# A change to a kernel

A Trainium2 kernel in raw Bass for eight cores. Each change is traced through the code before it is run; then its result is given, and at the end why.

## The inputs

From the reference program:

~~~python
D_MODEL = 1024
BATCH = 16
SEQ = 2048
DEPTH = 4
N_MIXERS = 3
D_FF = 4 * D_MODEL
N_GROUPS = 4
GROUP_DIM = D_MODEL // N_GROUPS
POOL_WINDOWS = (2, 4, 8, 16)
CONV_WIDTH = 31
CONV_PAD = CONV_WIDTH // 2
D_CONV = D_MODEL
NORM_EPS = 1e-6
LN_EPS = 1e-5
RES_SCALE = (2 * DEPTH) ** -0.5
kernel_name = 'hybrid_pool_conv_fourier_encoder'
def setup_inputs(seed: int = 0) -> dict:
    key = jax.random.key(seed)
    keys = iter(jax.random.split(key, 64))
    f32 = jnp.float32
    def dense(shape, fan_in, scale=1.0):
        return jax.random.normal(next(keys), shape, f32) * (scale * fan_in ** -0.5)
    def gain(n):
        return 1.0 + 0.02 * jax.random.normal(next(keys), (n,), f32)
    def bias(n):
        return 0.02 * jax.random.normal(next(keys), (n,), f32)
    inp = {'x': jax.random.normal(next(keys), (BATCH, SEQ, D_MODEL), f32)}
    def mlp_params(i):
        inp[f'l{i}_norm_mlp'] = gain(D_MODEL)
        inp[f'l{i}_mlp_up'] = dense((D_MODEL, D_FF), D_MODEL)
        inp[f'l{i}_mlp_down'] = dense((D_FF, D_MODEL), D_FF, RES_SCALE)
    def pool_params(i):
        inp[f'l{i}_norm_mix'] = gain(D_MODEL)
        inp[f'l{i}_pool_w_in'] = dense((D_MODEL, D_MODEL), D_MODEL)
        inp[f'l{i}_pool_w_group'] = dense((N_GROUPS, GROUP_DIM, GROUP_DIM), GROUP_DIM)
        inp[f'l{i}_pool_scale'] = gain(D_MODEL)
        inp[f'l{i}_pool_w_out'] = dense((D_MODEL, D_MODEL), D_MODEL, RES_SCALE)
        mlp_params(i)
    def conv_params(i):
        inp[f'l{i}_norm_mix'] = gain(D_MODEL)
        inp[f'l{i}_conv_w_in'] = dense((D_MODEL, 2 * D_CONV), D_MODEL)
        inp[f'l{i}_conv_dw'] = dense((CONV_WIDTH, D_CONV), CONV_WIDTH)
        inp[f'l{i}_conv_dw_bias'] = bias(D_CONV)
        inp[f'l{i}_conv_ln_g'] = gain(D_CONV)
        inp[f'l{i}_conv_ln_b'] = bias(D_CONV)
        inp[f'l{i}_conv_w_out'] = dense((D_CONV, D_MODEL), D_CONV, RES_SCALE)
        mlp_params(i)
    def fourier_params(i):
        inp[f'l{i}_norm_mix'] = gain(D_MODEL)
        inp[f'l{i}_fourier_w_in'] = dense((D_MODEL, D_MODEL), D_MODEL)
        inp[f'l{i}_fourier_w_out'] = dense((D_MODEL, D_MODEL), D_MODEL, RES_SCALE)
        mlp_params(i)
    pool_params(0)
    conv_params(1)
    fourier_params(2)
    pool_params(3)
    inp['final_norm'] = gain(D_MODEL)
    return inp
~~~

## The kernel

This version passes the check below. Parts that the changes do not touch are left out, as marked.

~~~python
import math
import contextlib
import numpy as np
import ml_dtypes
import concourse.bass as bass
import concourse.mybir as mybir
from concourse.bass_utils import run_bass_kernel_spmd
F32 = mybir.dt.float32
BF16 = mybir.dt.bfloat16
AF = mybir.ActivationFunctionType
ALU = mybir.AluOpType
POOL_WINDOWS = (2, 4, 8, 16)
KINDS = ("pool", "conv", "four", "pool")
CONV_W = 31
CONV_PAD = 15
NPE = 24
NORM_EPS = 1e-6
LN_EPS = 1e-5
TT = 512
S = 2048
D = 1024
FF = 4096
DC = D // 128
NT = S // TT
DG = 256
GC = 2
TC = S // 128
SL = 512
FCS = SL // 128
NSLAB = FF // SL
H2 = TC // 2
NCOL = DG + 2
ARENA = 220160
SEMS = ("const", "xin0", "xin1", "xin2", "xin3", "out0", "out1", "w0", "w1", "wx", "t0", "t1",
        "grp", "sq", "hm", "ln", "r", "evict", "part", "h", "xadd", "v", "dve")
def vec_layout():
    lay, off = {}, 0
    def put(name, n):
        nonlocal off
        lay[name] = off
        off += n
    for li, kind in enumerate(KINDS):
# ... lines 43 to 55 left out
def weight_shapes():
    out = {}
    for li, kind in enumerate(KINDS):
        if kind == "pool":
            out[f"l{li}_pool_w_in"] = (D, D)
            out[f"l{li}_pool_w_group"] = (4, DG, DG)
            out[f"l{li}_pool_w_out"] = (D, D)
        elif kind == "conv":
            out[f"l{li}_conv_w_in"] = (D, 2 * D)
            out[f"l{li}_conv_w_out"] = (D, D)
        else:
            out[f"l{li}_fourier_w_in"] = (D, D)
            out[f"l{li}_fourier_w_out_perm"] = (D, D)
            out[f"l{li}_fourier_w_out_x"] = (128, D)
        out[f"l{li}_mlp_up"] = (D, FF)
        out[f"l{li}_mlp_down"] = (FF, D)
    return out
def al(x, a=256):
    return (x + a - 1) // a * a
def tile(j):
    return slice(j * TT, (j + 1) * TT)
class Rot:
    def __init__(self, items):
        self.items = list(items)
        self.i = 0
    def next(self):
        v = self.items[self.i % len(self.items)]
        self.i += 1
        return v
class Kit:
    def __init__(self, nc, known, nseq):
        self.nc = nc
        self.nseq = nseq
        self.known = known
        self.value = {}
        self.total = dict.fromkeys(SEMS, 0)
        self.bank_of = {}
        self.holder = {}
    def tick(self, sem, *keys, by=1):
        self.total[sem] += by
        for key in keys:
            self.value[key] = (sem, self.total[sem])
        return self.sem[sem], by
    def at(self, *key):
        sem, n = self.known.get(key, ("const", 1))
        return self.sem[sem], n
    def bank(self, *key):
        return self.ps[:, self.known.get(("bank",) + key, 0), :]
    def take(self, kind, b, key):
        before = self.holder.get((kind, b))
        self.holder[kind, b] = key
        self.value[(kind,) + key] = b
        return before
    def which(self, kind, *key):
        return self.known.get((kind,) + key, 0)
    def view(self, off, dtype, dims):
# ... lines 112 to 124 left out
        return ap
    def vcol(self, name, c=0, n=1):
        o = self.vlay[name] + c
        return self.VEC[:, o:o + n]
    def lay_out(self):
# ... lines 130 to 145 left out
        H = 65536
        self.H_OFF = H
        self.H = v(H, BF16, (DC, S))
        F = 98304
        self.FLEX = F
        rt = F + 16384
        self.RT = [v(rt + i * TT * 4, F32, (TT,)) for i in range(NT)]
        self.SQT = v(rt + NT * TT * 4, BF16, (DC, TT))
        oo = rt + NT * TT * 4 + DC * TT * 2
        self.O = [v(oo + i * DC * TT * 4, F32, (DC, TT)) for i in range(2)]
        self.A = [v(F + i * FCS * TT * 2, BF16, (FCS, TT)) for i in range(2)]
        to = F + 2 * FCS * TT * 2
        self.TR = [v(to + i * TT * 4, F32, (TT,)) for i in range(3)]
        L = S + 16
        self.L = L
        o = F
        self.UB = []
        for _i in range(2):
            self.UB.append(v(o, F32, (L,))); o = al(o + L * 4)
        self.PT = v(o, F32, (L,)); o = al(o + L * 4)
        self.E1 = v(o, F32, (8,)); o = al(o + 32)
        self.PB = []
        for _i in range(2):
            self.PB.append(v(o, BF16, (GC, S))); o += GC * S * 2
        self.Y = v(o, BF16, (DC, S)); o += DC * S * 2
        assert o <= self.W_OFF
        VL = S + 2 * CONV_PAD
        hb, vb = DC * S * 2, VL * 2
        cend = H + DC * S * 4
        self.V = [v(H + hb + c * vb if c < DC - 1 else cend, BF16, (VL,)) for c in range(DC)]
# ... lines 176 to 179 left out
        for _i in range(2):
# ... lines 181 to 183 left out
        LT = [v(ln + i * TT * 4, F32, (TT,)) for i in range(10)]; ln += 10 * TT * 4
# ... lines 185 to 193 left out
        for _i in range(2):
            self.FD.append(v(o, BF16, (DC, TT))); o += DC * TT * 2
        self.F9 = []
        for _i in range(2):
# ... lines 198 to 201 left out
        assert o <= self.W_OFF, (o, self.W_OFF)
    def slab(self, n, *dims, off=0):
        return self.view(self.W_OFF + (n % 2) * self.WSLOT + off, BF16, dims)
def plan(nseq):
    number = {}
    for s in range(nseq):
        for li, kind in enumerate(KINDS):
            if kind == "pool":
                for g in range(4):
                    number["pin", s, li, g] = len(number)
            elif kind == "conv":
                for c in range(DC):
                    number["cin", s, li, c] = len(number)
            else:
                number["fin", s, li] = len(number)
            number["wout", s, li] = len(number)
            for b in range(NSLAB):
                number["mlp", s, li, b] = len(number)
    return number
def pe_group(k, e, key, b):
    before = k.take("bank", b, key)
    if before is not None:
        e.wait_ge(*k.at("free", *before))
    return k.ps[:, b, :]
def pe_stats(k, e, n, j, late):
    bank = pe_group(k, e, ("st", n, j), k.rot_s.next())
    for c in range(DC):
        e.wait_ge(*k.at("sq", n, j, c))
        ins = e.matmul(bank, k.ONES, k.SQT[:, c, :] if late else k.H[:, c, tile(j)],
                       start=c == 0, stop=c == DC - 1)
    ins.then_inc(*k.tick("grp", ("st", n, j)))
def pe_h(k, e, n, j, c):
    e.wait_ge(*k.at("h", n, j, c))
def pe_project(k, e, s, li, j, src, rhs):
    w = k.slab(k.num["wout", s, li], DC, D)
    if j == 0:
        e.wait_ge(*k.at("w", k.num["wout", s, li]))
    for oc in range(DC):
        key = ("po", s, li, j, oc)
        bank = pe_group(k, e, key, k.rot_a.next())
        for kc in range(DC):
            if oc == 0:
                e.wait_ge(*k.at(src, s, li, j, kc))
            ins = e.matmul(bank, w[:, kc, oc * 128:(oc + 1) * 128], rhs(kc), start=kc == 0, stop=kc == DC - 1)
        ins.then_inc(*k.tick("grp", key, ("wdone", k.num["wout", s, li])))
def pe_pool(k, e, s, li):
    n = (s, 2 * li)
    def u_tile(ci, j):
        g, oc = divmod(ci, GC)
        num = k.num["pin", s, li, g]
        w = k.slab(num, DC, DG)
        e.wait_ge(*k.at("w", num))
        key = ("pa", s, li, ci, j)
        bank = pe_group(k, e, key, k.rot_a.next())
        for kc in range(DC):
            if ci < 2:
                pe_h(k, e, n, j, kc)
            ins = e.matmul(bank, w[:, kc, oc * 128:(oc + 1) * 128], k.H[:, kc, tile(j)],
                           start=kc == 0, stop=kc == DC - 1)
        ins.then_inc(*k.tick("grp", key))
    def group_out(g):
        w = k.slab(k.num["pin", s, li, g], GC, DG, off=DC * DG * 2)
        for oc in range(GC):
            for j in range(NT):
                key = ("pc", s, li, g, oc, j)
                bank = pe_group(k, e, key, k.rot_a.next())
                for kc in range(GC):
                    e.wait_ge(*k.at("p", s, li, g * GC + kc))
                    ins = e.matmul(bank, w[:, kc, oc * 128:(oc + 1) * 128], k.PB[g % 2][:, kc, tile(j)],
                                   start=kc == 0, stop=kc == GC - 1)
                ins.then_inc(*k.tick("grp", key, ("wdone", k.num["pin", s, li, g])))
    for j in range(NT - 1):
        u_tile(0, j)
    pe_stats(k, e, n, NT - 1, False)
    for j in range(NT - 1):
        u_tile(1, j)
    u_tile(0, NT - 1)
    u_tile(1, NT - 1)
    for ci in range(DC):
        if ci % GC == GC - 1:
            group_out(ci // GC)
        if ci + 2 < DC:
            for j in range(NT):
                u_tile(ci + 2, j)
    for j in range(NT):
        pe_project(k, e, s, li, j, "y", lambda kc: k.Y[:, kc, tile(j)])
        if j:
            pe_stats(k, e, (s, 2 * li + 1), j - 1, True)
def pe_conv(k, e, s, li):
    n = (s, 2 * li)
    def glu(c, tiles):
        num = k.num["cin", s, li, c]
        wv, wg = k.slab(num, DC, 128), k.slab(num, DC, 128, off=DC * 128 * 2)
        e.wait_ge(*k.at("w", num))
        for j in tiles:
            kv, kg = ("gv", s, li, c, j), ("gg", s, li, c, j)
            bv = pe_group(k, e, kv, k.rot_a.next())
            for kc in range(DC):
                if c < 2:
                    pe_h(k, e, n, j, kc)
                ins = e.matmul(bv, wv[:, kc, :], k.H[:, kc, tile(j)], start=kc == 0, stop=kc == DC - 1)
            ins.then_inc(*k.tick("grp", kv))
            bg = pe_group(k, e, kg, k.rot_a.next())
            for kc in range(DC):
                ins = e.matmul(bg, wg[:, kc, :], k.H[:, kc, tile(j)], start=kc == 0, stop=kc == DC - 1)
            ins.then_inc(*k.tick("grp", kg, ("wdone", num)))
    ln_banks = {}
    def ln_sums(j, c):
        if c == 0:
            b1, b2 = (2, 3) if j == 1 else (k.rot_s.next(), k.rot_s.next())
            ln_banks[j] = (pe_group(k, e, ("ls1", s, li, j), b1), pe_group(k, e, ("ls2", s, li, j), b2))
        b1, b2 = ln_banks[j]
        pair = 2 * (ln_turn(j, c) % 2)
        e.wait_ge(*k.at("lc", s, li, j, c))
        ins = e.matmul(b1, k.ONES, k.SQ[pair], start=c == 0, stop=c == DC - 1)
        ins.then_inc(*k.tick("grp", ("ls1", s, li, j)))
        e.wait_ge(*k.at("ls", s, li, j, c))
        ins = e.matmul(b2, k.ONES, k.SQ[pair + 1], start=c == 0, stop=c == DC - 1)
        ins.then_inc(*k.tick("grp", ("lmq", s, li, ln_turn(j, c)), ("ls2", s, li, j)))
    glu(0, range(NT - 1))
    pe_stats(k, e, n, NT - 1, False)
# ... lines 323 to 347 left out
        for oc in range(DC):
# ... lines 349 to 362 left out
    num = k.num["fin", s, li]
    win = k.slab(num, DC, D)
    e.wait_ge(*k.at("w", num))
    def proj(oc, j):
        key = ("fu", s, li, oc, j)
        bank = pe_group(k, e, key, k.rot_a.next())
        for kc in range(DC):
            if oc < 2:
                pe_h(k, e, n, j, kc)
            ins = e.matmul(bank, win[:, kc, oc * 128:(oc + 1) * 128], k.H[:, kc, tile(j)],
                           start=kc == 0, stop=kc == DC - 1)
        ins.then_inc(*k.tick("grp", key, ("wdone", num)))
# ... lines 375 to 381 left out
    for oc in range(2, DC):
# ... lines 383 to 393 left out
    num = k.num["wout", s, li]
    wout = k.slab(num, DC, D)
# ... lines 396 to 408 left out
        key = ("dft", s, li, j, 4, 0)
        bank = pe_group(k, e, key, k.rot_a.next())
# ... lines 411 to 420 left out
        for oc in range(DC):
# ... lines 422 to 438 left out
        num = k.num["mlp", s, li, b]
# ... lines 440 to 453 left out
    def down(i, b, j):
        w = k.slab(k.num["mlp", s, li, b], FCS, D, off=DC * SL * 2)
        for oc in range(DC):
            key = ("dn", s, li, b, j, oc)
            bank = pe_group(k, e, key, k.rot_d.next())
            for fc in range(FCS):
                if oc == 0:
                    e.wait_ge(*k.at("a", s, li, b, j, fc))
                ins = e.matmul(bank, w[:, fc, oc * 128:(oc + 1) * 128], k.A[i % 2][:, fc, :],
                               start=fc == 0, stop=fc == FCS - 1)
            ins.then_inc(*k.tick("grp", key, ("wdone", k.num["mlp", s, li, b])))
# ... lines 465 to 473 left out
def pe_end(k, e, s):
    more = s + 1 < k.nseq
    if more:
        pe_stats(k, e, (s + 1, 0), 1, False)
    pe_stats(k, e, (s, 8), NT - 1, False)
    if more:
        pe_stats(k, e, (s + 1, 0), 2, False)
def tensor_program(k, e):
    k.rot_s, k.rot_a = Rot([0, 1]), Rot(range(2, 8))
# ... lines 483 to 487 left out
        for li, kind in enumerate(KINDS):
# ... lines 489 to 496 left out
def act_squares(k, e, n, j):
    late = n[1] % 2 == 1
    for c in range(DC):
        e.wait_ge(*k.at("x", n, j, c))
        if late:
            g = k.vcol(f"l{n[1] // 2}_norm_mlp", c)
            e.activation(k.H[:, c, tile(j)], k.X[:, c, tile(j)], AF.Copy, scale=g).then_inc(*k.tick("hm", ("h", n, j, c)))
            if j:
                e.wait_ge(*k.at("st", n, j - 1))
            ins = e.activation(k.SQT[:, c, :], k.X[:, c, tile(j)], AF.Square)
        else:
            if n[1] == 8:
                e.wait_ge(*k.at("up", n[0], 3, NSLAB - 1, j, FCS - 1))
            elif n[1]:
                e.wait_ge(*k.at("up", n[0], n[1] // 2 - 1, NSLAB - 1, j, FCS - 1))
            elif n[0]:
                e.wait_ge(*k.at("st", (n[0] - 1, 8), j))
            ins = e.activation(k.H[:, c, tile(j)], k.X[:, c, tile(j)], AF.Square)
        ins.then_inc(*k.tick("sq", ("sq", n, j, c)))
def act_rms(k, e, n, j):
    if n[1] % 2:
        r = k.RT[j]
    else:
        i = k.rs_turn.next()
        before = k.take("rs", i, (n, j))
        if before is not None:
            e.wait_ge(*k.at("h", *before, DC - 1))
        r = k.RS[i]
    e.wait_ge(*k.at("st", n, j))
    e.activation(r, k.bank("st", n, j), AF.Ln, bias=k.vcol("eps", 0), scale=1.0 / D).then_inc(
        *k.tick("ln", ("free", "st", n, j), ("ln", n, j)))
    e.wait_ge(*k.at("ln", n, j))
    e.activation(r, r, AF.Exp, scale=-0.5).then_inc(*k.tick("r", ("r", n, j)))
def act_pool(k, e, s, li):
    n = (s, 2 * li)
    sc = f"l{li}_pool_scale"
    def u_tile(ci, j):
        if ci >= 2:
            e.wait_ge(*k.at("p", s, li, ci - 2))
        key = ("pa", s, li, ci, j)
        e.wait_ge(*k.at(*key))
        e.activation(k.UB[ci % 2][:, 8 + j * TT:8 + (j + 1) * TT], k.bank(*key), AF.Copy).then_inc(
            *k.tick("evict", ("free",) + key))
    def group_out(g):
        if g == 0 and s:
            e.wait_ge(*k.at("out", s - 1, 2))
            e.wait_ge(*k.at("out", s - 1, 3))
        for oc in range(GC):
            c = g * GC + oc
            for j in range(NT):
                key = ("pc", s, li, g, oc, j)
                e.wait_ge(*k.at(*key))
                e.activation(k.Y[:, c, tile(j)], k.bank(*key), AF.Copy, scale=k.vcol(sc, c)).then_inc(
                    *k.tick("evict", ("free",) + key, ("y", s, li, j, c)))
    for j in range(NT - 1):
        u_tile(0, j)
    act_rms(k, e, n, NT - 1)
    for j in range(NT - 1):
        u_tile(1, j)
    u_tile(0, NT - 1)
    u_tile(1, NT - 1)
    for ci in range(DC):
        if ci % GC == GC - 1:
            group_out(ci // GC)
        if ci + 2 < DC:
            for j in range(NT):
                u_tile(ci + 2, j)
    m = (s, 2 * li + 1)
    for j in range(NT):
        if j:
            act_rms(k, e, m, j - 1)
        act_squares(k, e, m, j)
def act_conv(k, e, s, li):
# ... lines 570 to 572 left out
    def gate(c, j):
        nonlocal turn
        key = ("gg", s, li, c, j)
        if turn >= 2:
            e.wait_ge(*k.at("vt", s, li, turn - 2))
        e.wait_ge(*k.at(*key))
        e.activation(k.SG[turn % 2], k.bank(*key), AF.Sigmoid).then_inc(
            *k.tick("evict", ("free",) + key, ("sg", s, li, c, j)))
        turn += 1
    def ln_parts(j, c):
        q = ln_turn(j, c)
        if q >= 2:
            e.wait_ge(*k.at("lmq", s, li, q - 2))
        e.wait_ge(*k.at("c", s, li, c, j))
        if c < DC - 1 or j >= 2:
            e.activation(k.SQ[2 * (q % 2)], k.C[:, c, tile(j)], AF.Copy).then_inc(*k.tick("part", ("lc", s, li, j, c)))
        e.activation(k.SQ[2 * (q % 2) + 1], k.C[:, c, tile(j)], AF.Square).then_inc(*k.tick("part", ("ls", s, li, j, c)))
    def rstd(j):
        e.wait_ge(*k.at("var", s, li, j))
        r = k.RSTD[j % 3]
        e.activation(r, r, AF.Ln, bias=k.vcol("eps", 1)).then_inc(*k.tick("ln", ("lnv", s, li, j)))
        e.wait_ge(*k.at("lnv", s, li, j))
        e.activation(r, r, AF.Exp, scale=-0.5).then_inc(*k.tick("r", ("rstd", s, li, j)))
    def swish(j):
        if j >= 2:
            e.wait_ge(*k.at("po", s, li, j - 2, DC - 1))
        for c in range(DC):
            e.wait_ge(*k.at("t1", s, li, j, c))
            e.activation(k.SLB[j % 2][:, c, :], k.T1[(j * DC + c) % 3], AF.Silu, bias=k.vcol(f"l{li}_conv_ln_b", c),
                         scale=k.vcol(f"l{li}_conv_ln_g", c)).then_inc(*k.tick("evict", ("y", s, li, j, c)))
    for j in range(NT - 1):
        gate(0, j)
# ... lines 605 to 633 left out
    scale = 1.0 / math.sqrt(S)
    def u_tile(oc, j):
        key = ("fu", s, li, oc, j)
        e.wait_ge(*k.at(*key))
        e.activation(k.UT[:, oc, tile(j)], k.bank(*key), AF.Copy).then_inc(
            *k.tick("evict", ("free",) + key, ("u", s, li, oc, j)))
# ... lines 640 to 646 left out
    for oc in range(2, DC):
# ... lines 648 to 666 left out
        key = ("dft", s, li, j, 4, 0)
# ... lines 668 to 680 left out
    def up(i):
        b, j = steps[i]
        if b == 0 and j == NT - 1:
            act_rms(k, e, n, j)
        if i >= 2:
            e.wait_ge(*k.at("dn", s, li, *steps[i - 2], DC - 1))
        for fc in range(FCS):
            e.wait_ge(*k.at("t", s, li, b, j, fc))
            e.activation(k.A[i % 2][:, fc, :], k.TR[(i * FCS + fc) % 3], AF.Square).then_inc(
                *k.tick("evict", ("a", s, li, b, j, fc)))
# ... lines 691 to 719 left out
        for li, kind in enumerate(KINDS):
# ... lines 721 to 727 left out
def dve_norm(k, e, n, j):
    g = "final_norm" if n[1] == 8 else f"l{n[1] // 2}_norm_mix"
    r = k.RS[k.which("rs", n, j)]
    e.wait_ge(*k.at("r", n, j))
    if n[1] == 8:
        if j >= 2:
            e.wait_ge(*k.at("out", n[0], j - 2))
        elif n[0]:
            e.wait_ge(*k.at("out", n[0] - 1, j + 2))
        o = k.O[j % 2]
        for c in range(DC):
            ins = e.scalar_tensor_tensor(o[:, c, :], k.X[:, c, tile(j)], k.vcol(g, c), r, ALU.mult, ALU.mult)
        ins.then_inc(*k.tick("h", ("h", n, j, DC - 1)))
        return
    for c in range(DC):
        e.scalar_tensor_tensor(k.H[:, c, tile(j)], k.X[:, c, tile(j)], k.vcol(g, c), r, ALU.mult, ALU.mult).then_inc(
            *k.tick("h", ("h", n, j, c)))
def dve_add(k, e, key, x):
    li, j, oc = key[2], key[-2], key[-1]
    e.wait_ge(*k.at(*key))
    xs = k.X[:, oc, tile(j)]
    e.tensor_tensor(xs, xs, k.bank(*key), ALU.add).then_inc(*k.tick("xadd", ("free",) + key, *x))
def dve_pool(k, e, s, li):
    n = (s, 2 * li)
    L = k.L
    m = (s, 2 * li + 1)
    for u in k.UB:
        e.memset(u[:, 0:8], 0.0)
        e.memset(u[:, 8 + S:L], 0.0).then_inc(*k.tick("dve", ("pads", s, li)))
    dve_norm(k, e, n, NT - 1)
    T, E1 = k.PT, k.E1
    if s:
        e.wait_ge(*k.at("out", s - 1, 2))
        e.wait_ge(*k.at("out", s - 1, 3))
    e.wait_ge(*k.at("pads", s, li))
    for ci in range(DC):
        g, oc = divmod(ci, GC)
        w = POOL_WINDOWS[g]
        half = w // 2
        U, P = k.UB[ci % 2], k.PB[g % 2]
        if g >= 2 and oc == 0:
            e.wait_ge(*k.at("pc", s, li, g - 2, GC - 1, NT - 1))
        for j in range(NT):
            e.wait_ge(*k.at("free", "pa", s, li, ci, j))
        if ci:
            e.wait_ge(*k.at("p", s, li, ci - 1))
        e.tensor_tensor(T[:, 0:L - 1], U[:, 0:L - 1], U[:, 1:L], ALU.add).then_inc(*k.tick("dve", ("pt", s, li, ci, 2)))
        cur = 2
        while cur < w:
            m_ = L - 2 * cur + 1
            e.wait_ge(*k.at("pt", s, li, ci, cur))
            e.tensor_tensor(T[:, 0:m_], T[:, 0:m_], T[:, cur:cur + m_], ALU.add).then_inc(
                *k.tick("dve", ("pt", s, li, ci, 2 * cur)))
            cur *= 2
        e.wait_ge(*k.at("pt", s, li, ci, w))
        e.scalar_tensor_tensor(P[:, oc, :], T[:, 8 - half:8 - half + S], 1.0 / w, U[:, 8:8 + S], ALU.mult,
                               ALU.subtract).then_inc(*k.tick("dve", ("pm", s, li, ci)))
        el = k.vcol("edges", g * 16, half)
        e.tensor_tensor(E1[:, 0:half], T[:, 8 - half:8], el, ALU.mult).then_inc(*k.tick("dve", ("e1", s, li, ci, 0)))
        e.wait_ge(*k.at("pm", s, li, ci))
        e.wait_ge(*k.at("e1", s, li, ci, 0))
        ins = e.tensor_tensor(P[:, oc, 0:half], E1[:, 0:half], U[:, 8:8 + half], ALU.subtract)
        nr = half - 1
        if nr > 0:
            ins.then_inc(*k.tick("dve", ("e1", s, li, ci, 1)))
            i0 = S - half + 1
            er = k.vcol("edges", g * 16 + 8, nr)
            e.wait_ge(*k.at("e1", s, li, ci, 1))
            e.tensor_tensor(E1[:, 0:nr], T[:, i0 + 8 - half:i0 + 8 - half + nr], er, ALU.mult).then_inc(
                *k.tick("dve", ("e1", s, li, ci, 2)))
            e.wait_ge(*k.at("e1", s, li, ci, 2))
            ins = e.tensor_tensor(P[:, oc, i0:S], E1[:, 0:nr], U[:, 8 + i0:8 + S], ALU.subtract)
        ins.then_inc(*k.tick("dve", ("p", s, li, ci)))
    for j in range(NT):
        for oc in range(DC):
            dve_add(k, e, ("po", s, li, j, oc), [("x", m, j, oc)])
def dve_conv(k, e, s, li):
# ... lines 805 to 808 left out
    for c in range(DC):
        e.memset(k.V[c][:, 0:CONV_PAD], 0.0)
        e.memset(k.V[c][:, CONV_PAD + S:], 0.0).then_inc(*k.tick("dve", ("vpad", s, li)))
    def gated(c, j):
        nonlocal turn
        key = ("gv", s, li, c, j)
        e.wait_ge(*k.at(*key))
        e.wait_ge(*k.at("sg", s, li, c, j))
        e.tensor_tensor(k.V[c][:, CONV_PAD + j * TT:CONV_PAD + (j + 1) * TT], k.bank(*key), k.SG[turn % 2],
                        ALU.mult).then_inc(*k.tick("v", ("free",) + key, ("vt", s, li, turn), ("v", s, li, c, j)))
        turn += 1
    def diag(c):
        if c >= 2:
            e.wait_ge(*k.at("cv", s, li, c - 2, NT - 1))
        e.tensor_tensor(k.DIAG[c % 2][:, 0:NPE, :], k.IDENT.unsqueeze(1).broadcast_to([128, NPE, 128]),
                        k.vcol(dwo, c * CONV_W, NPE).unsqueeze(2).broadcast_to([128, NPE, 128]), ALU.mult).then_inc(
            *k.tick("dve", ("diag", s, li, c)))
    def ln_math(j):
        mean, rs = k.MEAN[j % 3], k.RSTD[j % 3]
        e.wait_ge(*k.at("ls2", s, li, j))
        e.tensor_scalar(mean, k.bank("ls1", s, li, j), 1.0 / D, None, ALU.mult).then_inc(
            *k.tick("dve", ("free", "ls1", s, li, j), ("mean", s, li, j)))
        e.wait_ge(*k.at("mean", s, li, j))
        e.tensor_tensor(k.MSQ, mean, mean, ALU.mult).then_inc(*k.tick("dve", ("msq", s, li, j)))
        e.wait_ge(*k.at("msq", s, li, j))
        e.scalar_tensor_tensor(rs, k.bank("ls2", s, li, j), 1.0 / D, k.MSQ, ALU.mult, ALU.subtract).then_inc(
            *k.tick("dve", ("free", "ls2", s, li, j), ("var", s, li, j)))
    def normalize(j):
        mean, rs = k.MEAN[j % 3], k.RSTD[j % 3]
        for c in range(DC):
            q = j * DC + c
            t1 = k.T1[q % 3]
            if q >= 3:
                e.wait_ge(*k.at("y", s, li, (q - 3) // DC, (q - 3) % DC))
            e.tensor_tensor(t1, k.C[:, c, tile(j)], mean, ALU.subtract).then_inc(*k.tick("dve", ("t0", s, li, j, c)))
            if c == 0:
                e.wait_ge(*k.at("rstd", s, li, j))
            e.wait_ge(*k.at("t0", s, li, j, c))
            e.tensor_tensor(t1, t1, rs, ALU.mult).then_inc(*k.tick("dve", ("t1", s, li, j, c)))
# ... lines 848 to 890 left out
        for oc in range(DC):
# ... lines 892 to 899 left out
    scale = 1.0 / math.sqrt(S)
# ... lines 901 to 924 left out
        for oc in range(DC):
# ... lines 926 to 931 left out
    def up(i):
        b, j = steps[i]
        if b == 0:
            e.wait_ge(*k.at("r", (s, 2 * li + 1), j))
        for fc in range(FCS):
            q = i * FCS + fc
            key = ("up", s, li, b, j, fc)
            e.wait_ge(*k.at(*key))
            if q >= 3:
                e.wait_ge(*k.at("a", s, li, *steps[(q - 3) // FCS], (q - 3) % FCS))
            e.scalar_tensor_tensor(k.TR[q % 3], k.bank(*key), 0.0, k.RT[j], ALU.max, ALU.mult).then_inc(
                *k.tick("v", ("free",) + key, ("t", s, li, b, j, fc)))
# ... lines 944 to 947 left out
        for oc in range(DC):
# ... lines 949 to 959 left out
def vector_program(k, e):
# ... lines 961 to 963 left out
    for s in range(k.nseq):
        for li, kind in enumerate(KINDS):
# ... lines 966 to 971 left out
            dve_mlp(k, e, s, li)
def rows(ap):
    return ap.rearrange("(kc p) n -> p kc n", p=128)
def gpsimd_program(k, e):
    w = k.w
    def load(n, parts):
        if n >= 2:
            e.wait_ge(*k.at("wdone", n - 2))
        for off, dims, src in parts:
            e.dma_start(out=k.slab(n, *dims, off=off), in_=src).then_inc(*k.tick(f"w{n % 2}", ("w", n), by=16))
    for s in range(k.nseq):
        for li, kind in enumerate(KINDS):
            if kind == "pool":
                win, wg, wo = w[f"l{li}_pool_w_in"], w[f"l{li}_pool_w_group"], w[f"l{li}_pool_w_out"]
                for g in range(4):
                    load(k.num["pin", s, li, g], [(0, (DC, DG), rows(win[:, g * DG:(g + 1) * DG])),
                                                  (DC * DG * 2, (GC, DG), rows(wg[g]))])
            elif kind == "conv":
                win, wo = w[f"l{li}_conv_w_in"], w[f"l{li}_conv_w_out"]
                for c in range(DC):
# ... lines 992 to 995 left out
                win, wo = w[f"l{li}_fourier_w_in"], w[f"l{li}_fourier_w_out_perm"]
                load(k.num["fin", s, li], [(0, (DC, D), rows(win))])
                e.dma_start(out=k.W9, in_=w[f"l{li}_fourier_w_out_x"]).then_inc(*k.tick("wx", ("w9", s, li), by=16))
            load(k.num["wout", s, li], [(0, (DC, D), rows(wo))])
            up, dn = w[f"l{li}_mlp_up"], w[f"l{li}_mlp_down"]
            for b in range(NSLAB):
                load(k.num["mlp", s, li, b], [(0, (DC, SL), rows(up[:, b * SL:(b + 1) * SL])),
                                              (DC * SL * 2, (FCS, D), rows(dn[b * SL:(b + 1) * SL, :]))])
def sync_program(k, e):
# ... lines 1005 to 1007 left out
    def load_x(s, j):
        e.dma_start(out=k.X[:, :, tile(j)], in_=k.xT[s][:, tile(j)].rearrange("(c p) t -> p c t", p=128)).then_inc(
            *k.tick(f"xin{j}", *[("x", (s, 0), j, c) for c in range(DC)], by=16))
    for j in range(NT):
        load_x(0, j)
    for s in range(k.nseq):
# ... lines 1014 to 1020 left out
        for j in range(NT):
            e.wait_ge(*k.at("h", (s, 8), j, DC - 1))
            e.dma_start(out=k.outT[s][:, tile(j)].rearrange("(c p) t -> p c t", p=128), in_=k.O[j % 2]).then_inc(
                *k.tick(f"out{j % 2}", ("out", s, j), by=16))
            if s + 1 < k.nseq:
# ... lines 1026 to 1028 left out
def ln_turn(j, c):
    if j < 2:
        return j * (DC - 1) + c if c < DC - 1 else 2 * (DC - 1) + j
    return 2 * DC + (j - 2) * DC + c
def program(nseq, known):
# ... lines 1034 to 1036 left out
    k.xT = nc.dram_tensor("xT", [nseq, D, S], F32, kind="ExternalInput").ap()
    k.vecs = nc.dram_tensor("vecs", [128, nv], F32, kind="ExternalInput").ap()
    k.cmat = nc.dram_tensor("cmat", [128, 256], BF16, kind="ExternalInput").ap()
    k.dftc = nc.dram_tensor("dftc", [128, GC, NCOL], BF16, kind="ExternalInput").ap()
    k.dfts = nc.dram_tensor("dfts", [NT, 2, 128, 2, H2, TT], BF16, kind="ExternalInput").ap()
    k.w = {name: nc.dram_tensor(name, list(shape), F32, kind="ExternalInput").ap()
           for name, shape in weight_shapes().items()}
    k.outT = nc.dram_tensor("outT", [nseq, D, S], F32, kind="ExternalOutput").ap()
    k.num = plan(nseq)
    with contextlib.ExitStack() as es:
        es.enter_context(nc.allow_low_precision("bf16 matmul operands, fp32 accumulation"))
        k.arena = es.enter_context(nc.sbuf_tensor("arena", [128, ARENA // 4], F32))
        k.ps = es.enter_context(nc.psum_tensor("ps", [128, 8, TT], F32))
        k.lay_out()
        k.sem = {name: es.enter_context(nc.semaphore(f"s_{name}")) for name in SEMS}
# ... lines 1052 to 1058 left out
def build(nseq):
    _nc, known = program(nseq, {})
    nc, again = program(nseq, known)
    assert again == known
    return nc
def pack_vecs(inputs):
    lay, nv = vec_layout()
    V = np.zeros((128, nv), np.float32)
    for name, off in lay.items():
        if name == "edges":
            for wi, w in enumerate(POOL_WINDOWS):
                h = w // 2
                for i in range(h):
                    V[:, off + (wi * 2 + 0) * 8 + i] = 1.0 / (i + h)
                for m in range(h - 1):
                    i = S - h + 1 + m
                    V[:, off + (wi * 2 + 1) * 8 + m] = 1.0 / (S - i + h)
        elif name == "eps":
            V[:, off] = NORM_EPS
            V[:, off + 1] = LN_EPS
        elif name.endswith("conv_dw"):
            dw = np.asarray(inputs[name], np.float32)
            V[:, off:off + DC * CONV_W] = dw.T.reshape(DC, 128, CONV_W).transpose(1, 0, 2).reshape(128, DC * CONV_W)
        else:
            V[:, off:off + DC] = np.asarray(inputs[name], np.float32).reshape(DC, 128).T
    return V
def const_tables():
    bf = ml_dtypes.bfloat16
    cmat = np.zeros((128, 256), np.float32)
    cmat[:, 0:128] = 1.0
    cmat[:, 128:256] = np.eye(128, dtype=np.float32)
    hk = DG // 2
    a = np.arange(DG, dtype=np.float64)
    ang = 2.0 * np.pi * np.outer(a, np.arange(hk, dtype=np.float64)) / DG
    csc = np.zeros((DG, NCOL), np.float64)
    csc[:, 0:hk] = np.cos(ang)
    csc[:, hk:2 * hk] = np.sin(ang)
    csc[:, 2 * hk] = np.cos(np.pi * a)
    csc /= math.sqrt(DG)
    csc = csc.reshape(GC, 128, NCOL).transpose(1, 0, 2)
    n = np.arange(S, dtype=np.int64)
    ang2 = 2.0 * np.pi * (np.outer(n, n) % S).astype(np.float64) / S
    tab = np.stack([np.cos(ang2), np.sin(ang2)], axis=0)
    tab = tab.reshape(2, 2, H2, 128, NT, TT).transpose(4, 1, 3, 0, 2, 5)
    return cmat.astype(bf), np.ascontiguousarray(csc).astype(bf), np.ascontiguousarray(tab).astype(bf)
def make_in_maps(inputs, shards):
    cmat, csc, tab = const_tables()
    base = {"vecs": pack_vecs(inputs), "cmat": cmat, "dftc": csc, "dfts": tab}
    for name in weight_shapes():
        if "fourier_w_out_" not in name:
            base[name] = np.ascontiguousarray(np.asarray(inputs[name], np.float32))
    for li, kind in enumerate(KINDS):
        if kind != "four":
            continue
        wo = np.asarray(inputs[f"l{li}_fourier_w_out"], np.float32)
        perm = np.zeros_like(wo)
# ... lines 1115 to 1121 left out
    return [dict(base, xT=x) for x in shards]
def kernel(**inputs):
    x = np.asarray(inputs["x"], np.float32)
    ncores = 8
    nseq = x.shape[0] // ncores
    xT = np.ascontiguousarray(x.transpose(0, 2, 1))
    shards = [xT[i * nseq:(i + 1) * nseq] for i in range(ncores)]
    nc = build(nseq)
    in_maps = make_in_maps(inputs, shards)
    res = run_bass_kernel_spmd(nc, in_maps, core_ids=list(range(ncores)))
    outT = np.concatenate([np.asarray(r["outT"]) for r in res.results], axis=0)
    return np.ascontiguousarray(outT.transpose(0, 2, 1)).astype(np.float32)
~~~

## The check

Each version is built for the chip and then run in the instruction-level simulator with its race detector on. The run must end, and the outputs must be finite and agree with the reference within bounds. A version can fail by a data race, a semaphore race, a deadlock, NaN or inf, wrong values, a read of memory that it has not written, or a refusal by the build. The simulator fills memory that was never written with NaN and refuses most reads of bytes that still belong to an earlier tile. The race detector takes semaphore waits and drains, with what follows from them, as order. Queue order serves between TensorE's matmuls and transposes, except in the row-tile case below; on another engine it does not order a compute instruction's write after an earlier compute instruction's read, whatever the distance. It also counts as data races, when nothing orders them, two engines on one PSUM bank and 32-partition quadrant, reads included; two matmuls from different row tiles of one tiling mode into one bank and quadrant; and two Pool instructions in which different Q7 cores both read or both write the same 16 partitions, the cores being counted from each operand's start partition. A wait on an engine's compute instruction covers its earlier compute instructions. Most reads of SBUF or PSUM bytes last written under another tensor's name are refused, padding included.

## Change 1, to the kernel above

~~~diff
--- before.py
+++ after.py
@@ -10,6 +10,7 @@
 AF = mybir.ActivationFunctionType
 ALU = mybir.AluOpType
 POOL_WINDOWS = (2, 4, 8, 16)
+POOL_ORDER = (3, 2, 1, 0)
 KINDS = ("pool", "conv", "four", "pool")
 CONV_W = 31
 CONV_PAD = 15
@@ -58,7 +59,7 @@
     for li, kind in enumerate(KINDS):
         if kind == "pool":
             out[f"l{li}_pool_w_in"] = (D, D)
-            out[f"l{li}_pool_w_group"] = (4, DG, DG)
+            out[f"l{li}_pool_w_group_t"] = (4, DG, DG)
             out[f"l{li}_pool_w_out"] = (D, D)
         elif kind == "conv":
             out[f"l{li}_conv_w_in"] = (D, 2 * D)
@@ -148,26 +149,21 @@
         self.H = v(H, BF16, (DC, S))
         F = 98304
         self.FLEX = F
-        rt = F + 16384
+        rt = F
         self.RT = [v(rt + i * TT * 4, F32, (TT,)) for i in range(NT)]
         self.SQT = v(rt + NT * TT * 4, BF16, (DC, TT))
-        oo = rt + NT * TT * 4 + DC * TT * 2
+        oo = F + 32768
         self.O = [v(oo + i * DC * TT * 4, F32, (DC, TT)) for i in range(2)]
-        self.A = [v(F + i * FCS * TT * 2, BF16, (FCS, TT)) for i in range(2)]
-        to = F + 2 * FCS * TT * 2
+        self.A = [v(F + 16384 + i * FCS * TT * 2, BF16, (FCS, TT)) for i in range(2)]
+        to = F + 16384 + 2 * FCS * TT * 2
         self.TR = [v(to + i * TT * 4, F32, (TT,)) for i in range(3)]
-        L = S + 16
-        self.L = L
         o = F
         self.UB = []
         for _i in range(2):
-            self.UB.append(v(o, F32, (L,))); o = al(o + L * 4)
-        self.PT = v(o, F32, (L,)); o = al(o + L * 4)
-        self.E1 = v(o, F32, (8,)); o = al(o + 32)
-        self.PB = []
-        for _i in range(2):
-            self.PB.append(v(o, BF16, (GC, S))); o += GC * S * 2
-        self.Y = v(o, BF16, (DC, S)); o += DC * S * 2
+            self.UB.append(v(o, F32, (16 + S + 8,))); o += (16 + S + 8) * 4
+        self.PT = v(o, F32, (S + 16,)); o += (S + 16) * 4
+        self.PB = v(o, BF16, (DC, S)); o += DC * S * 2
+        self.COMP = v(o, BF16, (DC, D)); o += DC * D * 2
         assert o <= self.W_OFF
         VL = S + 2 * CONV_PAD
         hb, vb = DC * S * 2, VL * 2
@@ -207,14 +203,15 @@
     for s in range(nseq):
         for li, kind in enumerate(KINDS):
             if kind == "pool":
-                for g in range(4):
+                for g in POOL_ORDER:
                     number["pin", s, li, g] = len(number)
             elif kind == "conv":
                 for c in range(DC):
                     number["cin", s, li, c] = len(number)
             else:
                 number["fin", s, li] = len(number)
-            number["wout", s, li] = len(number)
+            if kind != "pool":
+                number["wout", s, li] = len(number)
             for b in range(NSLAB):
                 number["mlp", s, li, b] = len(number)
     return number
@@ -232,22 +229,11 @@
     ins.then_inc(*k.tick("grp", ("st", n, j)))
 def pe_h(k, e, n, j, c):
     e.wait_ge(*k.at("h", n, j, c))
-def pe_project(k, e, s, li, j, src, rhs):
-    w = k.slab(k.num["wout", s, li], DC, D)
-    if j == 0:
-        e.wait_ge(*k.at("w", k.num["wout", s, li]))
-    for oc in range(DC):
-        key = ("po", s, li, j, oc)
-        bank = pe_group(k, e, key, k.rot_a.next())
-        for kc in range(DC):
-            if oc == 0:
-                e.wait_ge(*k.at(src, s, li, j, kc))
-            ins = e.matmul(bank, w[:, kc, oc * 128:(oc + 1) * 128], rhs(kc), start=kc == 0, stop=kc == DC - 1)
-        ins.then_inc(*k.tick("grp", key, ("wdone", k.num["wout", s, li])))
 def pe_pool(k, e, s, li):
     n = (s, 2 * li)
+    chunks = [g * GC + oc for g in POOL_ORDER for oc in range(GC)]
     def u_tile(ci, j):
-        g, oc = divmod(ci, GC)
+        g, oc = divmod(chunks[ci], GC)
         num = k.num["pin", s, li, g]
         w = k.slab(num, DC, DG)
         e.wait_ge(*k.at("w", num))
@@ -259,17 +245,19 @@
             ins = e.matmul(bank, w[:, kc, oc * 128:(oc + 1) * 128], k.H[:, kc, tile(j)],
                            start=kc == 0, stop=kc == DC - 1)
         ins.then_inc(*k.tick("grp", key))
-    def group_out(g):
-        w = k.slab(k.num["pin", s, li, g], GC, DG, off=DC * DG * 2)
+    def compose(g):
+        num = k.num["pin", s, li, g]
+        wg = k.slab(num, GC, DG, off=DC * DG * 2)
+        wo = k.slab(num, GC, D, off=(DC + GC) * DG * 2)
+        e.wait_ge(*k.at("wgs", s, li, g))
         for oc in range(GC):
-            for j in range(NT):
-                key = ("pc", s, li, g, oc, j)
+            for h in range(2):
+                key = ("pw", s, li, g, oc, h)
                 bank = pe_group(k, e, key, k.rot_a.next())
                 for kc in range(GC):
-                    e.wait_ge(*k.at("p", s, li, g * GC + kc))
-                    ins = e.matmul(bank, w[:, kc, oc * 128:(oc + 1) * 128], k.PB[g % 2][:, kc, tile(j)],
+                    ins = e.matmul(bank, wg[:, kc, oc * 128:(oc + 1) * 128], wo[:, kc, tile(h)],
                                    start=kc == 0, stop=kc == GC - 1)
-                ins.then_inc(*k.tick("grp", key, ("wdone", k.num["pin", s, li, g])))
+                ins.then_inc(*k.tick("grp", key, ("wdone", num)))
     for j in range(NT - 1):
         u_tile(0, j)
     pe_stats(k, e, n, NT - 1, False)
@@ -279,12 +267,21 @@
     u_tile(1, NT - 1)
     for ci in range(DC):
         if ci % GC == GC - 1:
-            group_out(ci // GC)
+            compose(chunks[ci] // GC)
         if ci + 2 < DC:
             for j in range(NT):
                 u_tile(ci + 2, j)
     for j in range(NT):
-        pe_project(k, e, s, li, j, "y", lambda kc: k.Y[:, kc, tile(j)])
+        for oc in range(DC):
+            key = ("po", s, li, j, oc)
+            bank = pe_group(k, e, key, k.rot_a.next())
+            for ci, c in enumerate(chunks):
+                if j == 0 and oc == 0:
+                    e.wait_ge(*k.at("comp", s, li, c // GC))
+                    e.wait_ge(*k.at("p", s, li, ci))
+                ins = e.matmul(bank, k.COMP[:, c, oc * 128:(oc + 1) * 128], k.PB[:, c, tile(j)],
+                               start=ci == 0, stop=ci == DC - 1)
+            ins.then_inc(*k.tick("grp", key))
         if j:
             pe_stats(k, e, (s, 2 * li + 1), j - 1, True)
 def pe_conv(k, e, s, li):
@@ -529,25 +526,24 @@
     e.activation(r, r, AF.Exp, scale=-0.5).then_inc(*k.tick("r", ("r", n, j)))
 def act_pool(k, e, s, li):
     n = (s, 2 * li)
-    sc = f"l{li}_pool_scale"
+    m = (s, 2 * li + 1)
     def u_tile(ci, j):
         if ci >= 2:
             e.wait_ge(*k.at("p", s, li, ci - 2))
         key = ("pa", s, li, ci, j)
         e.wait_ge(*k.at(*key))
-        e.activation(k.UB[ci % 2][:, 8 + j * TT:8 + (j + 1) * TT], k.bank(*key), AF.Copy).then_inc(
+        e.activation(k.UB[ci % 2][:, 16 + j * TT:16 + (j + 1) * TT], k.bank(*key), AF.Copy).then_inc(
             *k.tick("evict", ("free",) + key))
-    def group_out(g):
-        if g == 0 and s:
+    def compose(g):
+        if s and g == POOL_ORDER[0]:
             e.wait_ge(*k.at("out", s - 1, 2))
             e.wait_ge(*k.at("out", s - 1, 3))
         for oc in range(GC):
-            c = g * GC + oc
-            for j in range(NT):
-                key = ("pc", s, li, g, oc, j)
+            for h in range(2):
+                key = ("pw", s, li, g, oc, h)
                 e.wait_ge(*k.at(*key))
-                e.activation(k.Y[:, c, tile(j)], k.bank(*key), AF.Copy, scale=k.vcol(sc, c)).then_inc(
-                    *k.tick("evict", ("free",) + key, ("y", s, li, j, c)))
+                e.activation(k.COMP[:, g * GC + oc, tile(h)], k.bank(*key), AF.Copy).then_inc(
+                    *k.tick("evict", ("free",) + key, ("comp", s, li, g)))
     for j in range(NT - 1):
         u_tile(0, j)
     act_rms(k, e, n, NT - 1)
@@ -557,11 +553,10 @@
     u_tile(1, NT - 1)
     for ci in range(DC):
         if ci % GC == GC - 1:
-            group_out(ci // GC)
+            compose(POOL_ORDER[ci // GC])
         if ci + 2 < DC:
             for j in range(NT):
                 u_tile(ci + 2, j)
-    m = (s, 2 * li + 1)
     for j in range(NT):
         if j:
             act_rms(k, e, m, j - 1)
@@ -749,55 +744,55 @@
     e.tensor_tensor(xs, xs, k.bank(*key), ALU.add).then_inc(*k.tick("xadd", ("free",) + key, *x))
 def dve_pool(k, e, s, li):
     n = (s, 2 * li)
-    L = k.L
     m = (s, 2 * li + 1)
+    T = k.PT
     for u in k.UB:
-        e.memset(u[:, 0:8], 0.0)
-        e.memset(u[:, 8 + S:L], 0.0).then_inc(*k.tick("dve", ("pads", s, li)))
+        e.memset(u[:, 0:16], 0.0)
+        e.memset(u[:, 16 + S:], 0.0).then_inc(*k.tick("dve", ("pads", s, li)))
     dve_norm(k, e, n, NT - 1)
-    T, E1 = k.PT, k.E1
     if s:
         e.wait_ge(*k.at("out", s - 1, 2))
         e.wait_ge(*k.at("out", s - 1, 3))
     e.wait_ge(*k.at("pads", s, li))
     for ci in range(DC):
-        g, oc = divmod(ci, GC)
+        g, oc = divmod(POOL_ORDER[ci // GC] * GC + ci % GC, GC)
         w = POOL_WINDOWS[g]
         half = w // 2
-        U, P = k.UB[ci % 2], k.PB[g % 2]
-        if g >= 2 and oc == 0:
-            e.wait_ge(*k.at("pc", s, li, g - 2, GC - 1, NT - 1))
+        if oc == 0:
+            num = k.num["pin", s, li, g]
+            wg = k.slab(num, GC, DG, off=DC * DG * 2)
+            e.wait_ge(*k.at("w", num))
+            for kc in range(GC):
+                e.tensor_scalar(wg[:, kc, :], wg[:, kc, :], k.vcol(f"l{li}_pool_scale", g * GC + kc), 1.0 / w,
+                                ALU.mult, ALU.mult).then_inc(*k.tick("dve", ("wgs", s, li, g)))
+        U, P = k.UB[ci % 2], k.PB[:, g * GC + oc, :]
+        u = U[:, 16:16 + S]
         for j in range(NT):
             e.wait_ge(*k.at("free", "pa", s, li, ci, j))
+        if w == 2:
+            e.tensor_tensor(P, U[:, 15:15 + S], u, ALU.subtract).then_inc(*k.tick("dve", ("pd", s, li, ci)))
+            e.wait_ge(*k.at("pd", s, li, ci))
+            e.memset(P[:, 0:1], 0.0).then_inc(*k.tick("dve", ("p", s, li, ci)))
+            continue
         if ci:
             e.wait_ge(*k.at("p", s, li, ci - 1))
-        e.tensor_tensor(T[:, 0:L - 1], U[:, 0:L - 1], U[:, 1:L], ALU.add).then_inc(*k.tick("dve", ("pt", s, li, ci, 2)))
-        cur = 2
-        while cur < w:
-            m_ = L - 2 * cur + 1
-            e.wait_ge(*k.at("pt", s, li, ci, cur))
-            e.tensor_tensor(T[:, 0:m_], T[:, 0:m_], T[:, cur:cur + m_], ALU.add).then_inc(
-                *k.tick("dve", ("pt", s, li, ci, 2 * cur)))
-            cur *= 2
-        e.wait_ge(*k.at("pt", s, li, ci, w))
-        e.scalar_tensor_tensor(P[:, oc, :], T[:, 8 - half:8 - half + S], 1.0 / w, U[:, 8:8 + S], ALU.mult,
-                               ALU.subtract).then_inc(*k.tick("dve", ("pm", s, li, ci)))
-        el = k.vcol("edges", g * 16, half)
-        e.tensor_tensor(E1[:, 0:half], T[:, 8 - half:8], el, ALU.mult).then_inc(*k.tick("dve", ("e1", s, li, ci, 0)))
-        e.wait_ge(*k.at("pm", s, li, ci))
-        e.wait_ge(*k.at("e1", s, li, ci, 0))
-        ins = e.tensor_tensor(P[:, oc, 0:half], E1[:, 0:half], U[:, 8:8 + half], ALU.subtract)
-        nr = half - 1
-        if nr > 0:
-            ins.then_inc(*k.tick("dve", ("e1", s, li, ci, 1)))
-            i0 = S - half + 1
-            er = k.vcol("edges", g * 16 + 8, nr)
-            e.wait_ge(*k.at("e1", s, li, ci, 1))
-            e.tensor_tensor(E1[:, 0:nr], T[:, i0 + 8 - half:i0 + 8 - half + nr], er, ALU.mult).then_inc(
-                *k.tick("dve", ("e1", s, li, ci, 2)))
-            e.wait_ge(*k.at("e1", s, li, ci, 2))
-            ins = e.tensor_tensor(P[:, oc, i0:S], E1[:, 0:nr], U[:, 8 + i0:8 + S], ALU.subtract)
-        ins.then_inc(*k.tick("dve", ("p", s, li, ci)))
+        if w == 4:
+            e.tensor_tensor(T[:, 0:S + 4], U[:, 13:13 + S + 4], U[:, 14:14 + S + 4], ALU.add).then_inc(
+                *k.tick("dve", ("pt", s, li, ci, 0)))
+            e.wait_ge(*k.at("pt", s, li, ci, 0))
+            e.tensor_tensor(T[:, 0:S + 1], T[:, 0:S + 1], T[:, 2:S + 3], ALU.add).then_inc(
+                *k.tick("dve", ("pt", s, li, ci, 1)))
+        else:
+            e.tensor_tensor_scan(T[:, 0:S + half - 1], U[:, 16:16 + S + half - 1],
+                                 U[:, 16 - w:16 - w + S + half - 1], 0.0, ALU.add, ALU.subtract).then_inc(
+                *k.tick("dve", ("pt", s, li, ci, 1)))
+        e.wait_ge(*k.at("pt", s, li, ci, 1))
+        t = T[:, half - 1:half - 1 + S]
+        e.tensor_tensor(t[:, 0:half], t[:, 0:half], k.vcol("edges", g * 16, half), ALU.mult)
+        e.tensor_tensor(t[:, S - half + 1:S], t[:, S - half + 1:S], k.vcol("edges", g * 16 + 8, half - 1),
+                        ALU.mult).then_inc(*k.tick("dve", ("pe", s, li, ci)))
+        e.wait_ge(*k.at("pe", s, li, ci))
+        e.scalar_tensor_tensor(P, u, -float(w), t, ALU.mult, ALU.add).then_inc(*k.tick("dve", ("p", s, li, ci)))
     for j in range(NT):
         for oc in range(DC):
             dve_add(k, e, ("po", s, li, j, oc), [("x", m, j, oc)])
@@ -982,10 +977,11 @@
     for s in range(k.nseq):
         for li, kind in enumerate(KINDS):
             if kind == "pool":
-                win, wg, wo = w[f"l{li}_pool_w_in"], w[f"l{li}_pool_w_group"], w[f"l{li}_pool_w_out"]
-                for g in range(4):
+                win, wg, wo = w[f"l{li}_pool_w_in"], w[f"l{li}_pool_w_group_t"], w[f"l{li}_pool_w_out"]
+                for g in POOL_ORDER:
                     load(k.num["pin", s, li, g], [(0, (DC, DG), rows(win[:, g * DG:(g + 1) * DG])),
-                                                  (DC * DG * 2, (GC, DG), rows(wg[g]))])
+                                                  (DC * DG * 2, (GC, DG), rows(wg[g])),
+                                                  ((DC + GC) * DG * 2, (GC, D), rows(wo[g * DG:(g + 1) * DG, :]))])
             elif kind == "conv":
                 win, wo = w[f"l{li}_conv_w_in"], w[f"l{li}_conv_w_out"]
                 for c in range(DC):
@@ -996,7 +992,8 @@
                 win, wo = w[f"l{li}_fourier_w_in"], w[f"l{li}_fourier_w_out_perm"]
                 load(k.num["fin", s, li], [(0, (DC, D), rows(win))])
                 e.dma_start(out=k.W9, in_=w[f"l{li}_fourier_w_out_x"]).then_inc(*k.tick("wx", ("w9", s, li), by=16))
-            load(k.num["wout", s, li], [(0, (DC, D), rows(wo))])
+            if kind != "pool":
+                load(k.num["wout", s, li], [(0, (DC, D), rows(wo))])
             up, dn = w[f"l{li}_mlp_up"], w[f"l{li}_mlp_down"]
             for b in range(NSLAB):
                 load(k.num["mlp", s, li, b], [(0, (DC, SL), rows(up[:, b * SL:(b + 1) * SL])),
@@ -1069,10 +1066,9 @@
             for wi, w in enumerate(POOL_WINDOWS):
                 h = w // 2
                 for i in range(h):
-                    V[:, off + (wi * 2 + 0) * 8 + i] = 1.0 / (i + h)
+                    V[:, off + (wi * 2 + 0) * 8 + i] = w / (i + h)
                 for m in range(h - 1):
-                    i = S - h + 1 + m
-                    V[:, off + (wi * 2 + 1) * 8 + m] = 1.0 / (S - i + h)
+                    V[:, off + (wi * 2 + 1) * 8 + m] = w / (w - 1 - m)
         elif name == "eps":
             V[:, off] = NORM_EPS
             V[:, off + 1] = LN_EPS
@@ -1105,9 +1101,12 @@
     cmat, csc, tab = const_tables()
     base = {"vecs": pack_vecs(inputs), "cmat": cmat, "dftc": csc, "dfts": tab}
     for name in weight_shapes():
-        if "fourier_w_out_" not in name:
+        if "fourier_w_out_" not in name and not name.endswith("group_t"):
             base[name] = np.ascontiguousarray(np.asarray(inputs[name], np.float32))
     for li, kind in enumerate(KINDS):
+        if kind == "pool":
+            base[f"l{li}_pool_w_group_t"] = np.ascontiguousarray(
+                np.asarray(inputs[f"l{li}_pool_w_group"], np.float32).transpose(0, 2, 1))
         if kind != "four":
             continue
         wo = np.asarray(inputs[f"l{li}_fourier_w_out"], np.float32)
~~~

### Trace

1. Hunks in order.
   - `POOL_ORDER = (3, 2, 1, 0)`: groups run from window 16 down to 2.
   - `weight_shapes`: `pool_w_group` becomes `pool_w_group_t`.
   - `lay_out`: RT and SQT go to F, A and TR to F+16384; O is written as F+32768; UB is 2072 columns; PB holds eight chunks; COMP replaces Y; E1 goes.
   - `plan`: pin numbers follow the new order, with no pool `wout`.
   - PE: `pe_project` goes; `compose` multiplies the group and output weights; `po` reads COMP and PB.
   - ACT: UB data starts at column 16; `compose` evicts `pw` banks into COMP.
   - DVE: scales wg in place; scan, shifted adds or a difference form the windows; edges are multiplied in T.
   - Pool queue: a third DMA per pin slab. Host: edge factors times w, transposed group weights.

2. Space. UB0 is F..F+8288, UB1 to F+16576, PT (8256 bytes) to F+24832, PB (32768) to F+57600, COMP (16384) to F+73984. The old sum was 3×8448 + 256 + 16384 + 32768 = 74752, so the assert still holds. A pin slab takes 4096 + 1024 + 4096 = 9216 bytes; `fin` needs 16384 in the same slot. Every offset is a multiple of 4. Space closes.

3. Does the late norm write over live pool data? RT is F..F+8192, SQT F+8192..F+16384: both lie over UB, below PB. `act_squares` for m waits `("x", m, j, c)`, an xadd issued on DVE after all window work, and a wait on an engine's compute instruction covers its earlier compute ones, so UB reads are over. A is F+16384..F+24576, over a sliver of UB1 and PT. TR, F+24576..F+30720, covers PB chunks 0 and 1, but DVE writes TR after `up`, which PE finishes after its `po` matmuls. Closed.

4. Layer 3, or the next sequence, reuses these bytes. ACT's first UB0 write covers RT, which DVE read in `up`; ACT has waited `t` for the MLP steps before evicting `a`, and `t` follows each RT read. UB pads touch RT[0], SQT[0] and A[0] (F+16544..F+16576). The `dn` results that DVE adds come from PE after its A reads; the old UB0 left pad also lay on A[0]. The exact tail of `dve_mlp` is left out.

5. O stays where it was: F+16384+8192+8192 = F+32768. PB overlaps both O tiles and COMP overlaps O[1]. DVE waits `out` 2 and 3 before its loop; ACT waits them when `g == POOL_ORDER[0]`, its first compose. That guard follows the new order.

6. Other layers share F..F+32768. If C is fp32 from H, which `cend = H + DC*S*4` suggests, SQT moves from chunk 7 to chunk 5 at equal inner offsets and RT from 6 to 4. `normalize` reads chunk 5 before chunk 7 in every tile, so the move asks less order there. A and TR move to chunks 6 and 7, but their writes follow `r`, which follows all of SQT tile 0. The Fourier buffers and table loads are left out, so that overlap cannot be checked.

7. Is `pe_project` still called? The fragments of conv and Fourier show their own `for oc in range(DC)` loops, and Fourier its own `wout` slab. The complete conv call site is left out; no printed caller survives.

8. Window 16, ci=0. The scan adds `U[16+t]` to the state and subtracts `U[t]`, length 2055: reads end at columns 2070 and 2054, inside 2072. T[t] is the sum of u[t-15..t]; `t = T[7:7+S]` gives u[i-8..i+7], the old window. Window 8 starts at U[8], offset 3, and gives u[i-4..i+3]. Both pads are zeroed and `pads` is waited, so no NaN enters.

9. Window 4, ci=4: first add T[0:2052] from U[13..] and U[14..], last column 2065. The second reads T[2:2051], all written. T[1+i] is u[i-2..i+1]. The in-place add reads only itself and columns ahead, in a two-tensor add with no 2-port mode. Window 2, ci=6: u[i-1]-u[i], and the group's 1/2 makes it the mean minus u; column 0 becomes 0, and the memset waits `pd`. Correct.

10. Edges: left factor w/(i+h); right i = S-h+1+m has count w-1-m, matching the host table. The left multiply carries no increment, but the wait on `pe` covers it. Final P is t - w·u, divided by w through wg. T of ci+1 waits `p` of ci; ci 6 and 7 skip T. UB reuse on ACT waits `p` of ci-2, also posted by the window-2 branch.

11. Algebra. Row o of wg_t holds wg[i,o]; scaling partition o by pool_scale[o]/w and multiplying with wo rows gives COMP[i,n]. The Trainium skill's TensorE page gives `lhsT.T @ rhs`, so `po` sums COMP[i,n]·P[i]. Chunk c is used on both sides; N is 512, one bank.

12. Does the in-place wg write race? DVE waits `w` of the slab, all three DMAs (48 per load); PE compose waits `wgs`, whose value covers both kc. `wdone` comes from compose alone, but both u_tile passes of that group precede it: ci=1 composes group 3 after chunks 0 and 1, ci=3 group 2, ci=7 group 0. Load n+2 waits `wdone` n, hence `wgs` n, so no later DMA can raise the semaphore under DVE's wait. Closed.

13. Deadlock? ACT evicts u_tile(2) after `p` 0; DVE needs slab 0 and chunk 0's evictions. PE u_tile(4) needs the third pin slab, freed by compose at ci=1; u_tile(6) needs compose at ci=3, which waits `wgs` from DVE's ci=2 start, after `p` 1. Nothing points forward. MLP slabs 0 and 1 wait for composes at ci=5 and 7. Six rotating banks are freed in order by `("free","pw",...)`, evicted on ACT in PE's order.

14. `po` at j=0, oc=0 waits every `comp` and `p`; later groups follow on PE. Operand types are legal: bf16 SBUF matmul inputs, an fp32 pointer scalar, and one PSUM source per evict.

15. No fault follows from the printed lines. The riskiest new access is RT and SQT at F under the unseen Fourier buffers; in the pool layer it is SQT over UB, closed by the wait on `("x", m, j, c)`. The forecast is a pass, with the Fourier overlap as the remaining doubt, which would show as a race.

Verdict before the run: it passes the check (chance of passing: 77 in 100).

### Result

The version passed the check. It also gave the right result on a Trainium2 chip.

## Why change 1 passed

A near version failed with a data race:

~~~text
RaceCondition: Single-core race (core 0)
WRITE(arena) without proper synchronization with prior op READ(arena) which is DVE instruction #42, but this WRITE is only synchronized with DVE instructions through #41.
Prior Instruction I-38330 : DVE TensorScalarPtr out=[dt.bfloat16@arena_set+73856:[[110080, 128], [1, 2048]]] in=[dt.float32@arena_set+24592:[[55040, 128], [1, 2048]], -16, dt.float32@arena_set+28727:[[55040, 128], [1, 2048]]] op0=AluOpType.mult reverse0=False op1=AluOpType.add reverse1=False apply_transpose=False is_tensor_scalar_addr=False is_scalar_tensor_tensor=True is_tensor_tensor_scan=False negate_second_output=False  update:S[s_dve]++1
[cut]
~~~

From that version to this one:

~~~diff
--- before.py
+++ after.py
@@ -775,4 +775,6 @@
             e.memset(P[:, 0:1], 0.0).then_inc(*k.tick("dve", ("p", s, li, ci)))
             continue
+        if ci:
+            e.wait_ge(*k.at("p", s, li, ci - 1))
         if w == 4:
             e.tensor_tensor(T[:, 0:S + 4], U[:, 13:13 + S + 4], U[:, 14:14 + S + 4], ALU.add).then_inc(
~~~

The easiest place to break was the single scratch tile `T = k.PT`, which every chunk of windows 16, 8 and 4 rewrites. Such a chunk `ci` ends with `e.scalar_tensor_tensor(P, u, -float(w), t, ALU.mult, ALU.add)`, which reads `T`; the next of these chunks soon writes it by scan or add. Waits on `pt` and `pe` order that write after the edge multiplies, but not after this last read. The lines that do are `if ci:` and `e.wait_ge(*k.at("p", s, li, ci - 1))`, since `p` is posted by that read.

The near version lacks exactly them. Its prior op multiplies by -16: in0 is fp32 at 24592, byte 98368 = F+64, so column 16 of the first `UB`; in1 is at 28727, byte 114908, `T` column 7; out is bf16 at 73856, byte 147712, `PB` chunk 6. That is `ci` 0. The write is ordered only through #41, the edge multiply waited on by `pe`. The printed part of the message does not name the writer, but only the scan of `ci` 1 fits: ACT rewrites the first `UB` only after `p` of `ci` 0, and the edge multiplies of `ci` 1 wait on `pt` of that scan, which covers the earlier read.

The deciding rule is in the check: queue order on an engine other than TensorE does not order a compute instruction's write after an earlier compute instruction's read. Whether the near version would harm a chip was not run.

The trace in hindsight. The forecast was right. Step 10 decided it, with "T of ci+1 waits `p` of ci; ci 6 and 7 skip T", the very wait whose absence fails the near version. The byte totals 73984 and 74752, the scan length 2055 and the 9216-byte slab recount correctly. Step 15 named another place as riskiest, the buffers moved under the unseen Fourier code. Steps 4, 6 and 7 rested in part on left-out lines (the tail of `dve_mlp`, the type of C, the Fourier buffers, the conv call site). The passing run settles those overlaps and the missing `pe_project` for the checker, and the right result was also seen on the chip.

To carry over. When a window computation on VectorE is rewritten around one shared scratch tile, find the last read of that tile in each trip and check that before the next trip's first write stands a wait on that read's own increment or on that of a later VectorE compute instruction, or a drain, or an order that follows from such waits and drains through another engine, not only a wait on an earlier one.
